# A change to a kernel

A Trainium2 kernel in Tile. Each change is traced through the code before it is run; then its result is given, and at the end why.

## The inputs

From the reference program:

~~~python
D_MODEL = 1024
BATCH = 1
SEQ = 256
DEPTH = 1
DEC_BATCH = 1
DEC_SEQ = 256
PAST_LEN = 128
N_META = 16
GRID_W = 64
CONV_WIDTH = 512
CONV_GROUPS = 8
CONV_KERNEL = 3
N_HEADS = 8
N_KV_HEADS = 2
Q_PER_KV = N_HEADS // N_KV_HEADS
HEAD_DIM = 64
AXIS_DIM = HEAD_DIM // 2
ROPE_THETA = 10000.0
Q_BLOCK = 128
ATTN_WIDTH = N_HEADS * HEAD_DIM
KV_WIDTH = N_KV_HEADS * HEAD_DIM
MIX_WIDTH = CONV_WIDTH + ATTN_WIDTH
IN_WIDTH = 3 * CONV_WIDTH + ATTN_WIDTH + 2 * KV_WIDTH
IN_SPLITS = [CONV_WIDTH, 2 * CONV_WIDTH, 3 * CONV_WIDTH,
             3 * CONV_WIDTH + ATTN_WIDTH, 3 * CONV_WIDTH + ATTN_WIDTH + KV_WIDTH]
PEER_HEADS = 8
PEER_NKEYS = 128
PEER_EXPERTS = PEER_NKEYS * PEER_NKEYS
PEER_QDIM = 256
PEER_HALF = PEER_QDIM // 2
PEER_TOPK = 16
PEER_CHUNK = 256
EPS = 1e-6
kernel_name = 'hymba_conv_gqa_peer_encoder'
_drawn_inputs = setup_inputs
def setup_inputs(seed: int = 0) -> dict:
    key = jax.random.key(seed)
    ks = jax.random.split(key, 16)
    nrm = jax.random.normal
    f32 = jnp.float32
    return {
        'x_prompt': nrm(ks[0], (BATCH, SEQ, D_MODEL), f32),
        'x_sample': nrm(ks[1], (DEC_BATCH, DEC_SEQ, D_MODEL), f32),
        'meta_tokens': nrm(ks[2], (N_META, D_MODEL), f32),
        'norm_mix_g': 1.0 + 0.05 * nrm(ks[3], (DEPTH, D_MODEL), f32),
        'w_in': nrm(ks[4], (DEPTH, D_MODEL, IN_WIDTH), f32) * D_MODEL ** -0.5,
        'conv_w': nrm(ks[5], (DEPTH, CONV_KERNEL, CONV_WIDTH), f32) * CONV_KERNEL ** -0.5,
        'q_norm_g': 1.0 + 0.05 * nrm(ks[6], (DEPTH, HEAD_DIM), f32),
        'k_norm_g': 1.0 + 0.05 * nrm(ks[7], (DEPTH, HEAD_DIM), f32),
        'conv_out_g': 1.0 + 0.05 * nrm(ks[8], (DEPTH, CONV_WIDTH), f32),
        'attn_out_g': 1.0 + 0.05 * nrm(ks[9], (DEPTH, ATTN_WIDTH), f32),
        'w_out': nrm(ks[10], (DEPTH, MIX_WIDTH, D_MODEL), f32) * MIX_WIDTH ** -0.5,
        'norm_ffn_g': 1.0 + 0.05 * nrm(ks[11], (DEPTH, D_MODEL), f32),
        'peer_wq': nrm(ks[12], (DEPTH, D_MODEL, PEER_HEADS * PEER_QDIM), f32) * D_MODEL ** -0.5,
        'peer_subkeys': nrm(ks[13], (DEPTH, PEER_HEADS, 2, PEER_NKEYS, PEER_HALF), f32) * PEER_HALF ** -0.5,
        'peer_u': nrm(ks[14], (DEPTH, PEER_EXPERTS, D_MODEL), f32) * D_MODEL ** -0.5,
        'peer_v': nrm(ks[15], (DEPTH, PEER_EXPERTS, D_MODEL), f32) * 0.25,
    }
def setup_inputs(seed=0):
    import zlib
    import numpy as np
    out = dict(_drawn_inputs(seed))
    spreads = {}
    factors = {}
    for name, (base, spread) in spreads.items():
        noise = np.random.default_rng([zlib.crc32(name.encode()), seed]).standard_normal(out[name].shape)
        drawn = base * np.exp(spread * noise) if base else spread * noise
        out[name] = __import__('jax').numpy.asarray(drawn.astype(out[name].dtype))
    for name, factor in factors.items():
        out[name] = (out[name] * factor).astype(out[name].dtype)
    return out
~~~

## The kernel

This version passes the check below. Parts that the changes do not touch are left out, as marked.

~~~python
from contextlib import ExitStack
import concourse.bass as bass
import concourse.tile as tile
from concourse import mybir
from concourse.masks import make_identity
from concourse._compat import with_exitstack
F32 = mybir.dt.float32
F32R = mybir.dt.float32r
F16 = mybir.dt.float16
U32 = mybir.dt.uint32
AF = mybir.ActivationFunctionType
ALU = mybir.AluOpType
AX = mybir.AxisListType
PSUM = bass.MemoryType.PSUM
DRAM = bass.MemoryType.DRAM
P = 128
D = 1024
NC = 8
NT = 4
SEQ = 256
NM = 16
LK = NM + SEQ
EPS = 1e-6
NEG = -3.0e38
KTOP = 16
PH = 8
STARTS = [0, 16, 24, 29, 33, 36, 38, 40, 42, 43, 44, 45, 46, 47, 48, 49]
NCAND = 50
TD = 384
GSH = float(2 ** 14)
ST = 64
NST = TD // ST
JG = 8
OC = 8
RA = 56
RPH = 3
RPD = 3
HB = {"u": 2, "v": 3}
RB = {"u": 2, "v": 3}
GP2 = 0
GBUF = 5
GEND = 2
GLA = 2
WF = 3.0
@with_exitstack
def encoder_layer(ctx: ExitStack, tc: tile.TileContext, xp, xs_, meta, vec, w_in, w_out, wq,
                  skT, qkg, gffn, rope, iota16, dec, u_t, u_n, v_n, yp, ys, tap=None):
    nc = tc.nc
    act = nc.scalar
    dve = nc.vector
    pool = nc.gpsimd
    pe = nc.tensor
    if tap is None:
        tap = lambda *a: None
    def sb(name, bufs, side="left"):
        return tc.tile_pool(name=name, bufs=bufs, side=side, reuse_waits="tile")
    def ps(name, bufs):
        return tc.tile_pool(name=name, bufs=bufs, space=PSUM, reuse_waits="tile")
    cst = ctx.enter_context(sb("cst", 1))
    drm = ctx.enter_context(tc.tile_pool(name="drm", bufs=1, space=DRAM))
    h = cst.tile([P, NT, D], F32, name="h")
    def load_x(t):
        nc.sync.dma_start(h[:, t, :], (xp, xs_)[t // 2][(t % 2) * P:(t % 2 + 1) * P, :])
    load_x(0)
    ident = cst.tile([P, P], F32, name="ident")
    make_identity(nc, ident)
    ident16 = cst.tile([P, P], F16, name="ident16")
    dve.tensor_copy(ident16, ident)
    vecs = cst.tile([P, 36], F32, name="vecs")
    gmix = vecs[:, 0:8]
# ... lines 71 to 74 left out
    xg = cst.tile([P, D], F32, name="xg")
    mhalf = cst.tile([P, 16], F32, name="mhalf")
    pool.memset(mhalf, -0.5)
    NTD = TD // P
    T0 = NT - NTD
    def rms_scale(stats, src, col, tmp):
        act.activation(tmp, src, AF.Square, accum_out=stats[:, col:col + 1])
    def rsqrt(out, stats, n, scale):
        dve.tensor_scalar(stats, stats, scale, EPS, op0=ALU.mult, op1=ALU.add)
        pool.tensor_tensor(out, stats, mhalf[:stats.shape[0], :n], op=ALU.pow)
    def split_ps(hi, lo, psrc, g):
        act.activation(hi, psrc, AF.Copy, scale=g)
        dve.scalar_tensor_tensor(lo, psrc, g, hi.bitcast(F32), op0=ALU.mult, op1=ALU.subtract)
    with ExitStack() as p1:
        wp = p1.enter_context(sb("wp", 2))
        cat = p1.enter_context(sb("cat", 1))
        catT = [cat.tile([P, NC, 512], F32R, name=f"catT{i}") for i in range(2)]
# ... lines 92 to 97 left out
        def weights(src, s, eng, pool_=None):
            raw = wp.tile([P, NC, 256], F32, tag="wraw", name="wraw")
            eng.dma_start(raw, src[:, s])
            hi = wp.tile([P, NC, 256], F32R, tag="whi", name="whi")
            lo = wp.tile([P, NC, 256], F32R, tag="wlo", name="wlo")
            act.activation(hi, raw, AF.Copy)
            dve.tensor_tensor(lo, raw, hi.bitcast(F32), op=ALU.subtract)
            return hi, lo
        p1x = ExitStack()
        xtp = p1x.enter_context(sb("xtp", 1))
        xT = [xtp.tile([P, NC, 2, LK], F32R, name=f"xT{i}") for i in range(2)]
# ... lines 109 to 111 left out
        mt = tmp.tile([P, D], F32, tag="pr", name="mt", bufs=1)[:NM]
# ... lines 113 to 115 left out
        qg = one.tile([P, 4, 64], F32, name="qg")
        nc.sync.dma_start(qg, bass.AP(tensor=qkg.tensor, offset=qkg.offset, ap=[[0, P], [64, 4], [1, 64]]))
        rp = tmp.tile([P, 2, 2, 64], F32, tag="yn", name="rp")
        nc.sync.dma_start(rp, rope)
        def norm_x(t, ss):
            stat = tmp.tile([P, 1], F32, tag="stat", name="stat")
            rsqrt(stat, ss, 1, 1.0 / D)
            x = tmp.tile([P, D], F32, tag="xs", name="xs")
            dve.tensor_scalar(x, h[:, t, :], stat, None, op0=ALU.mult)
            return x
        def norm_T(dst, x, g):
            for c4 in range(2):
                pt = pst.tile([P, 4, P], F32, tag="tr", name="pt")
                for cc in range(4):
                    c = 4 * c4 + cc
                    pe.transpose(pt[:, cc, :], x[:, c * P:(c + 1) * P], ident)
                for cc in range(4):
                    c = 4 * c4 + cc
                    split_ps(dst(0, c), dst(1, c), pt[:, cc], g[:, c:c + 1])
        ss1 = tmp.tile([P, NT], F32, tag="ss1", name="ss1")
        for t in range(NT):
            sq = tmp.tile([P, D], F32, tag="sq", name="sq", bufs=1)
            rms_scale(ss1, h[:, t, :], t, sq)
            norm_T(lambda i, c: xT[i][:, c, t // 2, NM + (t % 2) * P:NM + (t % 2 + 1) * P], norm_x(t, ss1[:, t:t + 1]), gmix)
            if t == 1:
                mstat = one.tile([NM, 2], F32, name="mstat")
                sq = tmp.tile([P, D], F32, tag="sq", name="sq", bufs=1)
# ... lines 143 to 145 left out
                pm = pst.tile([P, NC, NM], F32, tag="tr", name="pm")
                for c in range(NC):
                    pe.transpose(pm[:, c, :], mt[:, c * P:(c + 1) * P], ident[:NM, :NM])
                mg = tmp.tile([P, NC, NM], F32, tag="kd", name="mg")
                dve.tensor_tensor(mg, pm, gmix[:, :, None].to_broadcast([P, NC, NM]), op=ALU.mult)
                for s in range(2):
                    act.activation(xT[0][:, :, s, 0:NM], mg, AF.Copy)
                    dve.tensor_tensor(xT[1][:, :, s, 0:NM], mg, xT[0][:, :, s, 0:NM].bitcast(F32), op=ALU.subtract)
        tap("xT0", xT[0].bitcast(F32))
        tap("xT1", xT[1].bitcast(F32))
        rt = one.tile([P, 2, 4, 64], F32, name="rt")
# ... lines 157 to 159 left out
        qT = one.tile([P, 4, 512], F32, tag="qT", name="qT")
        kT = one.tile([P, 2, 2, LK], F32, name="kT")
        v_sb = one.tile([P, NT, P], F32, name="v_sb")
        vm = one.tile([NM, P], F32, name="vm")
        vblk = one.tile([P, 8, 64], F32, name="vblk")
        pool.memset(vblk, 0.0)
        def mm3(out, st_, mv, lo_first=False):
            n = 0
            for c in range(NC):
                for a, b in ((0, 0), (0, 1), (1, 0)):
                    pe.matmul(out, st_(a, c), mv(b, c), start=(n == 0), stop=(n == 3 * NC - 1))
                    n += 1
        def normrope(pq, nh, qt, kind, name):
            n = nh * 64
            view = pq.rearrange("p (h d) -> p h d", d=64)
            sq = tmp.tile([P, D], F32, tag="sq", name="sq", bufs=1)
            act.activation(sq[:, :n], pq, AF.Square)
            stat = tmp.tile([P, 8], F32, tag="qst", name="qst")
            dve.tensor_reduce(stat[:, :nh], sq[:, :n].rearrange("p (h d) -> p h d", d=64), axis=AX.X, op=ALU.add)
            rsqrt(stat[:, 4:4 + nh], stat[:, :nh], nh, 1.0 / 64)
            a = tmp.tile([P, nh, 64], F32, tag="ra", name="ra")
            b = tmp.tile([P, nh, 64], F32, tag="rb", name="rb")
            dve.tensor_tensor(a, view, rt[:, qt:qt + 1, kind, :].to_broadcast([P, nh, 64]), op=ALU.mult)
            v5 = pq.rearrange("p (h a f d) -> p h a f d", a=2, f=2, d=16)
            b5 = b.rearrange("p h (a f d) -> p h a f d", a=2, f=2)
            s5 = rt[:, qt:qt + 1, kind + 1, :].rearrange("p o (a f d) -> p o a f d", a=2, f=2)
# ... lines 186 to 189 left out
            dve.tensor_tensor(a, a, stat[:, 4:4 + nh, None].to_broadcast([P, nh, 64]), op=ALU.mult)
            return a
        def k_T(a, rows, dst):
            pk = pst.tile([P, 2, P], F32, tag="tr", name="pk")
            for kv in range(2):
                kd = tmp.tile([P, 2, 64], F32, tag="kd", name="kd")
                dve.tensor_copy(kd[:rows], a[:rows, kv:kv + 1, :].to_broadcast([rows, 2, 64]))
                pe.transpose(pk[:, kv, :rows], kd[:rows].rearrange("p a d -> p (a d)"), ident[:rows, :rows])
            for d_ in dst:
                act.activation(d_, pk[:, :, :rows], AF.Copy)
        w2 = w_kv
        for t in (0, 1, -1, 2, 3):
            pk = psm.tile([P, 256], F32, tag="mm", name="pkv")
            if t < 0:
                mm3(pk, lambda a, c: xT[a][:, c, 0, 0:P], lambda b, c: w2[b][:, c, :])
                sq = tmp.tile([P, D], F32, tag="sq", name="sq", bufs=1)
                act.activation(sq[:NM, :P], pk[:NM, :P], AF.Square)
                stat = tmp.tile([P, 8], F32, tag="qst", name="qst")
                dve.tensor_reduce(stat[:NM, :2], sq[:NM, :P].rearrange("p (h d) -> p h d", d=64), axis=AX.X, op=ALU.add)
                rsqrt(stat[:NM, 4:6], stat[:NM, :2], 2, 1.0 / 64)
                a = tmp.tile([P, 4, 64], F32, tag="ra", name="ra")
# ... lines 211 to 213 left out
                k_T(a, NM, [kT[:, :, 0, 0:NM], kT[:, :, 1, 0:NM]])
                act.activation(vm, pk[:NM, P:256], AF.Copy)
                for hd in range(8):
                    nc.sync.dma_start(vblk[hd * NM:(hd + 1) * NM, hd, :], vm[:, (hd // 4) * 64:(hd // 4) * 64 + 64])
            else:
                s, qt = t // 2, t % 2
                mm3(pk, lambda a, c: xT[a][:, c, s, NM + qt * P:NM + (qt + 1) * P], lambda b, c: w2[b][:, c, :])
                a = normrope(pk[:, :P], 2, qt, 2, "k")
                k_T(a, P, [kT[:, :, s, NM + qt * P:NM + (qt + 1) * P]])
                act.activation(v_sb[:, t, :], pk[:, P:256], AF.Copy)
        for sl in range(2):
            hi, lo = weights(w_in, 1 + sl, nc.sync)
            w2 = (hi, lo)
            for t in range(NT):
                s, qt = t // 2, t % 2
                pq = psm.tile([P, 256], F32, tag="mm", name="pq")
                mm3(pq, lambda a, c: xT[a][:, c, s, NM + qt * P:NM + (qt + 1) * P], lambda b, c: w2[b][:, c, :])
                a = normrope(pq, 4, qt, 0, "q")
                pt = pst.tile([P, 2, P], F32, tag="tr", name="ptq")
                av = a.rearrange("p h d -> p (h d)")
                for i in range(2):
                    pe.transpose(pt[:, i, :], av[:, i * P:(i + 1) * P], ident)
                act.activation(qT[:, 2 * sl:2 * sl + 2, t * P:(t + 1) * P], pt, AF.Copy, scale=0.125)
        tap("qT", qT)
        tap("kT", kT)
        tap("vblk", vblk)
        def attention(t):
            s = t // 2
            pr = tmp.tile([P, 8, LK], F32, tag="pr", name="pr", bufs=1)
            sm = tmp.tile([P, 4, 8], F32, tag="sm", name="sm")
            pv = psv.tile([P, 8, 64], F32, tag="pv", name="pv")
            for hd in range(8):
                o = (hd % 2) * 64
                psc = pss.tile([P, LK], F32, tag="sc", name="psc")
                pe.matmul(psc, qT[o:o + 64, hd // 2, t * P:(t + 1) * P], kT[o:o + 64, hd // 4, s, :], start=True, stop=True)
                dve.tensor_reduce(sm[:, 1, hd:hd + 1], psc, axis=AX.X, op=ALU.max, negate=True)
                act.activation(pr[:, hd, :], psc, AF.Exp, bias=sm[:, 1, hd:hd + 1],
                               accum_out=sm[:, 2, hd:hd + 1])
            pmt = pst.tile([P, P], F32, tag="tr", name="pmt")
            prm = tmp.tile([P, 8, NM], F32, tag="prm", name="prm")
            dve.tensor_copy(prm, pr[:, :, 0:NM])
            pe.transpose(pmt, prm.rearrange("p h m -> p (h m)"), ident)
            pms = tmp.tile([P, P], F32, tag="pms", name="pms")
            act.activation(pms, pmt, AF.Copy)
            pe.matmul(pv.rearrange("p h d -> p (h d)"), pms, vblk.rearrange("p h d -> p (h d)"),
                      start=True, stop=False, skip_group_check=True)
            for h2 in range(4):
                pt = pst.tile([P, 2, 2, P], F32, tag="tr", name="ptp")
                for a in range(2):
                    for b in range(2):
                        pe.transpose(pt[:, a, b, :], pr[:, 2 * h2 + a, NM + b * P:NM + (b + 1) * P], ident)
                pT = tmp.tile([P, 2, 2, P], F32, tag="pT", name="pT")
                act.activation(pT, pt, AF.Copy)
                for b in range(2):
                    for a in range(2):
                        hd = 2 * h2 + a
                        kv = hd // 4
                        pe.matmul(pv[:, hd, :], pT[:, a, b, :], v_sb[:, 2 * s + b, kv * 64:(kv + 1) * 64],
                                  start=False, stop=(b == 1), skip_group_check=True)
            return pv, sm
        def attention_out(t, pv, sm):
            sq = tmp.tile([P, D], F32, tag="sq", name="sq", bufs=1)
            act.activation(sq[:, :512], pv, AF.Square)
            st2 = tmp.tile([P, 4, 8], F32, tag="st2", name="st2")
            dve.tensor_reduce(st2[:, 0], sq[:, :512].rearrange("p (h d) -> p h d", d=64), axis=AX.X, op=ALU.add)
            dve.reciprocal(st2[:, 1], sm[:, 2])
            dve.tensor_tensor(st2[:, 0], st2[:, 0], st2[:, 1], op=ALU.mult)
            dve.tensor_tensor(st2[:, 0], st2[:, 0], st2[:, 1], op=ALU.mult)
            rsqrt(st2[:, 2], st2[:, 0], 8, 1.0 / 64)
            dve.tensor_tensor(st2[:, 3], st2[:, 2], st2[:, 1], op=ALU.mult)
            yn = tmp.tile([P, 8, 64], F32, tag="yn", name="yn")
            dve.tensor_tensor(yn, pv, st2[:, 3, :, None].to_broadcast([P, 8, 64]), op=ALU.mult)
            pt = pst.tile([P, 4, P], F32, tag="tr", name="pty")
            ynf = yn.rearrange("p h d -> p (h d)")
            for i in range(4):
                pe.transpose(pt[:, i, :], ynf[:, i * P:(i + 1) * P], ident)
            for i in range(4):
                split_ps(catT[0][:, 4 + i, t * P:(t + 1) * P], catT[1][:, 4 + i, t * P:(t + 1) * P], pt[:, i, :], ag[:, i:i + 1])
        ones_b = one.tile([P, 2], F32, name="ones_b")
# ... lines 293 to 295 left out
        ycv = one.tile([P, 4, 512], F32, name="ycv")
        cst_ps = []
        wsl = {}
        def conv_w(n):
            sl = n // 2
            if sl not in wsl:
                wsl[sl] = weights(w_in, 3 + sl, nc.sync)
            return wsl[sl], (n % 2) * P
        def conv_chunk(i):
            cb = []
            for which in range(3):
                w2, o = conv_w(3 * i + which)
                for s in range(2):
                    n = 258 if which < 2 else 256
                    pc = psm.tile([P, 258], F32, tag="mm", name="pc")
                    mm3(pc[:, :n], lambda a, c: w2[a][:, c, o:o + P], lambda b, c: xT[b][:, c, s, LK - n:LK])
                    if which == 0:
                        cs = tmp.tile([P, 258], F32, tag="cs", name="cs")
                        act.activation(cs, pc, AF.Copy)
                        cb.append(cs)
                    elif which == 1:
                        u = tmp.tile([P, 258], F32, tag="u", name="u")
                        dve.tensor_tensor(u[:, 0:257], pc[:, 1:258], cb[s][:, 1:258], op=ALU.mult)
                        pool.memset(u[:, 257:258], 0.0)
                        y = tmp.tile([P, 256], F32, tag="cy", name="cy")
                        act.activation(y, u[:, 1:257], AF.Copy, scale=cw[:, i, 1:2])
                        dve.scalar_tensor_tensor(y, u[:, 0:256], cw[:, i, 0:1], y, op0=ALU.mult, op1=ALU.add)
                        dve.scalar_tensor_tensor(y, u[:, 2:258], cw[:, i, 2:3], y, op0=ALU.mult, op1=ALU.add)
                        cb[s] = y
                    else:
                        dve.tensor_tensor(ycv[:, i, s * SEQ:(s + 1) * SEQ], pc[:, :256], cb[s], op=ALU.mult)
        sel = one.tile([2, 2, 64], F32, name="sel")
        dve.tensor_copy(sel, ident[0:2, 0:2, None].to_broadcast([2, 2, 64]))
        def conv_norm(i):
            sq = tmp.tile([P, D], F32, tag="sq", name="sq", bufs=1)
            act.activation(sq[:, :512], ycv[:, i, :], AF.Square)
            pc = pst.tile([P, NT, 2], F32, tag="tr", name="pcs")
            for t in range(NT):
                pe.matmul(pc[:, t, :], sq[:, t * P:(t + 1) * P], ones_b, start=True, stop=True)
            cstat = tmp.tile([P, 2, NT, 2], F32, tag="cstat", name="cstat")
            dve.tensor_scalar(cstat[:, 0], pc, 1.0 / 64, EPS, op0=ALU.mult, op1=ALU.add)
            pool.tensor_tensor(cstat[:, 1], cstat[:, 0], mhalf[:, 0:8].rearrange("p (t a) -> p t a", a=2), op=ALU.pow)
            pcr = pst.tile([2, NT, P], F32, tag="tr", name="pcr")
            for t in range(NT):
                pe.transpose(pcr[:, t, :], cstat[:, 1, t, :], ident)
            crT = tmp.tile([2, 512], F32, tag="crT", name="crT", bufs=1)
            act.activation(crT, pcr.rearrange("p t q -> p (t q)"), AF.Copy)
            pb = pst.tile([P, 512], F32, tag="tr", name="pb")
            pe.matmul(pb, sel.rearrange("p a d -> p (a d)"), crT, start=True, stop=True)
            yn = tmp.tile([P, 512], F32, tag="yn", name="cyn")
            dve.scalar_tensor_tensor(yn, pb, cg[:, i:i + 1], ycv[:, i, :], op0=ALU.mult, op1=ALU.mult)
            act.activation(catT[0][:, i, :], yn, AF.Copy)
            dve.tensor_tensor(catT[1][:, i, :], yn, catT[0][:, i, :].bitcast(F32), op=ALU.subtract)
        for i in range(4):
            o = attention(i)
            if i:
                conv_norm(i - 1)
            conv_chunk(i)
            attention_out(i, *o)
        conv_norm(3)
        tap("catT0", catT[0].bitcast(F32))
        tap("catT1", catT[1].bitcast(F32))
        p1x.close()
        ss2 = one.tile([P, NT, 4], F32, name="ss2")
        for sl in range(4):
            w2 = weights(w_out, sl, nc.sync)
            for t in range(NT):
                po = psm.tile([P, 256], F32, tag="mm", name="po")
                mm3(po, lambda a, c: catT[a][:, c, t * P:(t + 1) * P], lambda b, c: w2[b][:, c, :])
                hs = h[:, t, sl * 256:(sl + 1) * 256]
                dve.tensor_tensor(hs, po, hs, op=ALU.add)
                sq = tmp.tile([P, D], F32, tag="sq", name="sq", bufs=1)
                act.activation(sq[:, :256], hs, AF.Square, accum_out=ss2[:, t, sl:sl + 1])
        tap("h", h)
        gf = one.tile([P, D], F32, tag="qT", name="gf")
# ... lines 371 to 374 left out
        xn0 = [xz.tile([P, NC, P], F32R, name=f"xz{i}") for i in range(2)]
        xf = [xnp.tile([P, NC, TD], F32R, name=f"xn{i}") for i in range(2)]
        for t in range(NT):
            sst = tmp.tile([P, 2], F32, tag="sst", name="sst")
            dve.tensor_reduce(sst[:, 0:1], ss2[:, t], axis=AX.X, op=ALU.add)
            rsqrt(sst[:, 1:2], sst[:, 0:1], 1, 1.0 / D)
            x = xg if t < T0 else tmp.tile([P, D], F32, tag="xs", name="xs")
            dve.scalar_tensor_tensor(x, h[:, t, :], sst[:, 1:2], gf, op0=ALU.mult, op1=ALU.mult)
            for c4 in range(2):
                pt = pst.tile([P, 4, P], F32, tag="tr", name="pt")
                for cc in range(4):
                    c = 4 * c4 + cc
                    pe.transpose(pt[:, cc, :], x[:, c * P:(c + 1) * P], ident)
                sl = slice(4 * c4, 4 * c4 + 4)
                o = (t - T0) * P
                hi, lo = (xn0[i][:, sl, :] if t < T0 else xf[i][:, sl, o:o + P] for i in range(2))
                act.activation(hi, pt, AF.Copy)
                dve.tensor_tensor(lo, pt, hi.bitcast(F32), op=ALU.subtract)
    selp = ctx.enter_context(sb("sel", 1))
    gate_all = selp.tile([P, NT, P], F32, name="gate_all")
    idx_i = selp.tile([P, NT, P], F16, name="idx_i")
    idx_j = selp.tile([P, NT, P], F16, name="idx_j")
    eidx = selp.tile([P, P], U32, name="eidx")
    pS = ctx.enter_context(ps("pS", 2))
    upool = ctx.enter_context(sb("upool", 2))
    apool = ctx.enter_context(sb("apool", 3))
    gdram = drm.tile([NST, P, P, ST], F32, name="gdram")
    rdram = drm.tile([P, RA, TD], F32, name="rdram")
    pe_mark = [None]
    def table(pool_, raw, j, kind, src):
        if j // 2 not in raw:
            r = pool_.tile([P, 2, D], F32, tag=kind + "raw", name=kind + "raw", bufs=RB[kind])
            nc.sync.dma_start(r, src[:, (j // 2) * 2:(j // 2) * 2 + 2])
            raw[j // 2] = r
        r = raw[j // 2][:, j % 2, :]
        hi = pool_.tile([P, D], F32R, tag=kind + "hi", name=kind + "hi", bufs=HB[kind])
        lo = pool_.tile([P, D], F32R, tag=kind + "lo", name=kind + "lo", bufs=HB[kind])
        act.activation(hi, r, AF.Copy)
        dve.tensor_tensor(lo, r, hi.bitcast(F32), op=ALU.subtract)
        return hi, lo
    uraw = {}
    def s_block(j):
        w2 = table(upool, uraw, j, "u", u_t)
        p = pS.tile([P, TD], F32, tag="S", name="pSj")
        n = 0
        for c in range(NC):
            for a, b in ((0, 0), (0, 1), (1, 0)):
                i = pe.matmul(p, w2[a][:, c * P:(c + 1) * P], xf[b][:, c, :], start=(n == 0), stop=(n == 3 * NC - 1))
                n += 1
        pe_mark[0] = i
        gl = apool.tile([P, TD], F32, tag="gl", name="gl")
        act.activation(gl, p, AF.Gelu)
        return gl
    ra_next = [0]
    def ra_block():
        j = ra_next[0]
        ra_next[0] += 1
        gl = s_block(j)
        act.dma_start(rdram[:, j, :], gl)
    GB = 16
    g_state = dict(u=0, v=0)
    pending = []
    def gather_issue():
        u, v = g_state["u"], g_state["v"]
        if u < P and u < v + 2 * GB:
            kind, k = "u", u
        elif v < P:
            kind, k = "v", v
        else:
            return
        g_state[kind] += 1
        r = ga.tile([P, D], F32, tag="g", name="grow")
        i = pool.indirect_dma_start(out=r, out_offset=None, in_=(u_n if kind == "u" else v_n),
                                    in_offset=bass.IndirectOffsetOnAxis(ap=eidx[:, k:k + 1], axis=0))
        if pe_mark[0] is not None:
            tc.add_manual_dep(i.ins, pe_mark[0].ins.name,
                              mybir.DependencyInfo(mybir.DependencyClass.Sync, mybir.DependencyReason.DATA),
                              reason="pace")
        pending.append((kind, k, r))
    def gather_use(n, after=None):
        for _ in range(min(n, len(pending))):
            kind, k, r = pending.pop(0)
            if kind == "u":
                i = dve.scalar_tensor_tensor(r, r, 1.0, xg, op0=ALU.mult, op1=ALU.mult, accum_out=dots[:, k:k + 1])
            else:
                i = dve.scalar_tensor_tensor(h[:, 0, :], r, aw[:, k:k + 1], h[:, 0, :], op0=ALU.mult, op1=ALU.add)
            if after is not None:
                tc.add_manual_dep(i.ins, after.ins.name,
                                  mybir.DependencyInfo(mybir.DependencyClass.NoSync, mybir.DependencyReason.DATA),
                                  reason="order")
            if kind == "u" and k % GB == GB - 1:
                sl = slice(k - GB + 1, k + 1)
                act.activation(aw[:, sl], dots[:, sl], AF.Gelu)
                dve.tensor_tensor(aw[:, sl], aw[:, sl], gate_all[:, 0, sl], op=ALU.mult)
    with ExitStack() as p2:
        psq = p2.enter_context(ps("psq", 2))
        psn = p2.enter_context(ps("psn", 2))
        psg = p2.enter_context(ps("psg", 2))
        with ExitStack() as p2a:
            tk = p2a.enter_context(sb("tk", 1))
            t2 = p2a.enter_context(sb("t2", 2))
            sk = tk.tile([P, 16, P], F32, name="sk")
            act.dma_start(sk, skT)
            dc = tk.tile([P, 3, 16, 16], F16, name="dc")
            act.dma_start(dc, dec)
            sv = tk.tile([P, NT, 16, KTOP], F32, name="sv")
            si = tk.tile([P, NT, 16, KTOP], U32, name="si")
            cv = tk.tile([P, NT, PH, KTOP], F32, name="cv")
            cp = tk.tile([P, NT, PH, KTOP], U32, name="cp")
            gs = tk.tile([P, NT, PH], F32, name="gs")
            scores = [tk.tile([P, NTD, P], F32, name=f"sc{i}") for i in range(16)]
            def top16(vals, idxs, src, n, tag):
                dve.max(vals[:, 0:8], src)
                dve.max_index(idxs[:, 0:8], vals[:, 0:8], src)
                s2 = t2.tile([P, n], F32, tag=tag, name=tag)
                dve.match_replace(s2, vals[:, 0:8], src, NEG)
                dve.max(vals[:, 8:16], s2)
                dve.max_index(idxs[:, 8:16], vals[:, 8:16], s2)
            def keys_top(hd, t):
                for hp in (2 * hd, 2 * hd + 1):
                    top16(sv[:, t, hp], si[:, t, hp], scores[hp][:, t - T0, :], P, "s2")
            def pairs_top(hd, ta, tb):
                n_t = tb - ta
                cd = t2.tile([P, NT, NCAND], F32, tag="cd", name="cd")[:, :n_t]
                s0 = sv[:, ta:tb, 2 * hd, :]
                s1 = sv[:, ta:tb, 2 * hd + 1, :]
                for a in range(5):
                    n = 16 // (a + 1)
                    o = STARTS[a]
                    dve.tensor_tensor(cd[:, :, o:o + n], s0[:, :, a:a + 1].to_broadcast([P, n_t, n]), s1[:, :, 0:n], op=ALU.add)
                dve.tensor_tensor(cd[:, :, 36:42].rearrange("p t (a b) -> p t a b", b=2),
                                  s0[:, :, 5:8, None].to_broadcast([P, n_t, 3, 2]),
                                  s1[:, :, None, 0:2].to_broadcast([P, n_t, 3, 2]), op=ALU.add)
                dve.tensor_tensor(cd[:, :, 42:50], s0[:, :, 8:16], s1[:, :, 0:1].to_broadcast([P, n_t, 8]), op=ALU.add)
                for t in range(ta, tb):
                    top16(cv[:, t, hd], cp[:, t, hd], cd[:, t - ta], NCAND, "c2")
            def gates(t):
                ge_ = gate_all[:, t].rearrange("p (h k) -> p h k", k=KTOP)
                dve.tensor_tensor(ge_, cv[:, t], cv[:, t, :, 0:1].to_broadcast([P, PH, KTOP]), op=ALU.subtract)
                act.activation(gate_all[:, t], gate_all[:, t], AF.Exp)
                dve.tensor_reduce(gs[:, t], ge_, axis=AX.X, op=ALU.add)
                dve.reciprocal(gs[:, t], gs[:, t])
                dve.tensor_tensor(ge_, ge_, gs[:, t, :, None].to_broadcast([P, PH, KTOP]), op=ALU.mult)
            def lookup(mask, tab2, out):
                w = t2.tile([P, PH, 16, 16], F16, tag="lk", name="lk", bufs=1)
                if tab2 is None:
                    dve.tensor_tensor(w.rearrange("p h a k -> p h (a k)"), mask.rearrange("p h a k -> p h (a k)"),
                                      dc[:, 1:2].rearrange("p o a k -> p o (a k)").to_broadcast([P, PH, 256]), op=ALU.mult)
                else:
                    dve.tensor_tensor(w.rearrange("p h a (k r) -> p (h a) k r", r=2),
                                      mask.rearrange("p h a (k r) -> p (h a) k r", r=2),
                                      tab2.rearrange("p h a r -> p (h a) r")[:, :, None, :].to_broadcast([P, PH * 16, 8, 2]),
                                      op=ALU.mult)
                n = 8
                while n > 1:
                    dve.tensor_tensor(w[:, :, 0:n, :], w[:, :, 0:n, :], w[:, :, n:2 * n, :], op=ALU.add)
                    n //= 2
                dve.tensor_tensor(out, w[:, :, 0, :], w[:, :, 1, :], op=ALU.add)
            def decode(t):
                s16 = t2.tile([P, 16, KTOP], F16, tag="s16", name="s16", bufs=1)
                dve.tensor_copy(s16, si[:, t])
                c16 = t2.tile([P, PH, KTOP], F16, tag="c16", name="c16", bufs=1)
                dve.tensor_copy(c16, cp[:, t])
                s4 = s16.rearrange("p (h q) k -> p h q k", q=2)
                di = t2.tile([P, PH, KTOP, 2], F16, tag="di", name="di", bufs=1)
                dj = t2.tile([P, PH, KTOP, 2], F16, tag="dj", name="dj", bufs=1)
# ... lines 541 to 544 left out
                mk = t2.tile([P, PH, 16, 16], F16, tag="mk", name="mk", bufs=1)
# ... lines 546 to 548 left out
                b16 = t2.tile([P, PH, KTOP], F16, tag="b16", name="b16", bufs=1)
                lookup(mk, None, b16)
                dve.tensor_tensor(b16, c16, b16, op=ALU.subtract)
                mk2 = t2.tile([P, PH, 16, 16], F16, tag="mk", name="mk2", bufs=1)
                dve.tensor_tensor(mk2, b16[:, :, None, :].to_broadcast([P, PH, 16, 16]),
                                  dc[:, 2:3].to_broadcast([P, PH, 16, 16]), op=ALU.is_equal)
                lookup(mk2, dj, idx_j[:, t].rearrange("p (h k) -> p h k", k=KTOP))
                if t < T0:
                    dve.scalar_tensor_tensor(eidx, idx_i[:, t], 128.0, idx_j[:, t], op0=ALU.mult, op1=ALU.add)
            with sb("wp2", 2) as wp:
                for hd in range(PH):
                    raw = wp.tile([P, NC, 256], F32, tag="wraw", name="qraw")
                    nc.sync.dma_start(raw, wq[:, hd])
                    hi = wp.tile([P, NC, 256], F32R, tag="whi", name="qhi")
                    lo = wp.tile([P, NC, 256], F32R, tag="wlo", name="qlo")
                    act.activation(hi, raw, AF.Copy)
                    dve.tensor_tensor(lo, raw, hi.bitcast(F32), op=ALU.subtract)
                    w2 = (hi, lo)
                    p0 = psg.tile([P, 256], F32, tag="g", name="p0")
                    n = 0
                    for c in range(NC):
                        for a, b in ((0, 0), (0, 1), (1, 0)):
                            pe.matmul(p0, xn0[a][:, c, :], w2[b][:, c, :], start=(n == 0), stop=(n == 3 * NC - 1))
                            n += 1
                    q0 = t2.tile([P, 256], F32, tag="q0", name="q0", bufs=1)
                    act.activation(q0, p0, AF.Copy)
                    p0t = psg.tile([P, 2, P], F32, tag="g", name="p0t")
                    for pp in range(2):
                        pe.transpose(p0t[:, pp, :], q0[:, pp * P:(pp + 1) * P], ident)
                    q0t = t2.tile([P, 2, P], F32, tag="q0t", name="q0t", bufs=1)
                    act.activation(q0t, p0t, AF.Copy)
                    p0s = psg.tile([P, 2, P], F32, tag="g", name="p0s")
                    for pp in range(2):
                        pe.matmul(p0s[:, pp, :], q0t[:, pp, :], sk[:, 2 * hd + pp, :], start=True, stop=True)
                    for pp in range(2):
                        top16(sv[:, 0, 2 * hd + pp], si[:, 0, 2 * hd + pp], p0s[:, pp, :], P, "s2")
                    pairs_top(hd, 0, T0)
                    for pp in range(2):
                        hp = 2 * hd + pp
                        pq = psq.tile([P, TD], F32, tag="q", name="pqq")
                        n = 0
                        for c in range(NC):
                            for a, b in ((0, 0), (0, 1), (1, 0)):
                                pe.matmul(pq, w2[a][:, c, pp * P:(pp + 1) * P], xf[b][:, c, :], start=(n == 0), stop=(n == 3 * NC - 1))
                                n += 1
                        qs = t2.tile([P, TD], F32, tag="qs", name="qs")
                        act.activation(qs, pq, AF.Copy)
                        pn = psn.tile([P, NTD, P], F32, tag="n", name="pn")
                        for t in range(NTD):
                            pe.matmul(pn[:, t, :], qs[:, t * P:(t + 1) * P], sk[:, hp, :], start=True, stop=True)
                        act.activation(scores[hp], pn, AF.Copy)
                ra_block()
                ra_block()
            xzp.__exit__(None, None, None)
            ga = ctx.enter_context(sb("ga", GBUF, "right"))
            dots = ga.tile([P, P], F32, name="dots", bufs=1)
            aw = ga.tile([P, P], F32, name="aw", bufs=1)
            for hd in range(PH):
                for t in range(T0, NT):
                    keys_top(hd, t)
                pairs_top(hd, T0, NT)
                for q in range(RPH):
                    ra_block()
                    if GP2 and q % GP2 == 0:
                        gather_use(1)
                        gather_issue()
            for t in range(T0, NT):
                gates(t)
            for t in (1, 2, 3, 0):
                if t < T0:
                    gates(t)
                decode(t)
# ... lines 621 to 628 left out
        io = og.tile([P, P], F16, name="io")
        act.dma_start(io, iota16)
        iv = io.rearrange("p (a r) -> p a r", r=2)
        v4 = lambda x: x.rearrange("p t (a r) -> p t a r", r=2)
        ra0 = ra_next[0]
        for s in range(NST):
            t = T0 + (s * ST) // P
            if (s * ST) % P == 0:
                pi = psn.tile([P, 2, P], F16, tag="n", name="pi")
                pe.transpose(pi[:, 0, :], idx_i[:, t], ident16)
                pe.transpose(pi[:, 1, :], idx_j[:, t], ident16)
                pg = psq.tile([P, P], F32, tag="q", name="pg")
                pe.transpose(pg, gate_all[:, t], ident)
                glf = og.tile([P, P], F32, tag="glf", name="glf", bufs=2)
                dup = og.tile([P, 4, P, 2], F16, tag="dup", name="dup", bufs=2)
# ... lines 644 to 648 left out
            gst = oh.tile([P, P, ST], F32, tag="gst", name="gst")
            for o in range(ST // OC):
                t0 = (s * ST) % P + o * OC
                oi = oh.tile([P, OC, P], F16, tag="oi", name="oi")
                oj = oh.tile([P, OC, P], F16, tag="oj", name="oj")
                gh = oh.tile([P, OC, P], F16, tag="gh", name="gh")
                gl = oh.tile([P, OC, P], F16, tag="gl16", name="gl16")
                sl4 = lambda k: dup[:, k, t0:t0 + OC, None, :].to_broadcast([P, OC, 64, 2])
                ib = iv[:, None, :, :].to_broadcast([P, OC, 64, 2])
                dve.tensor_tensor(v4(oi), sl4(0), ib, op=ALU.is_equal)
                dve.tensor_tensor(v4(oj), sl4(1), ib, op=ALU.is_equal)
                dve.tensor_tensor(v4(gh), v4(oj), sl4(2), op=ALU.mult)
                if (o % 4) < GLA:
                    for q in range(OC):
                        act.activation(gl[:, q, :], oj[:, q, :], AF.Copy, scale=glf[:, t0 + q:t0 + q + 1])
                else:
                    dve.tensor_tensor(v4(gl), v4(oj), sl4(3), op=ALU.mult)
                for q in range(OC // 4):
                    pg = psg.tile([P, 4, P], F32, tag="g", name="pgm")
                    for r in range(4):
                        k = 4 * q + r
                        pe.matmul(pg[:, r, :], oi[:, k, :], gh[:, k, :], start=True, stop=False)
                        pe.matmul(pg[:, r, :], oi[:, k, :], gl[:, k, :], start=False, stop=True)
                    tt = o * OC + 4 * q
                    act.activation(gst[:, :, tt:tt + 4].rearrange("p j t -> p t j"), pg, AF.Copy, scale=1.0 / GSH)
                want = ra0 + (RA - ra0) * (s * (ST // OC) + o + 1) // (NST * (ST // OC))
                while ra_next[0] < want:
                    ra_block()
                    if GP2 and ra_next[0] % GP2 == 0:
                        gather_use(1)
                        gather_issue()
            nc.sync.dma_start(gdram[s], gst)
    vp = ctx.enter_context(sb("vp", 2))
    gp = ctx.enter_context(sb("gp", 2))
    pacc = ctx.enter_context(ps("pacc", 1))
    acc = [[pacc.tile([P, 512], F32, name=f"acc{t}_{q}") for q in range(2)] for t in range(NTD)]
    vraw = {}
    vn3 = v_n.rearrange("(i j) d -> i j d", j=P)
    nra = RA // JG
    fresh = list(range(nra, P // JG))
    ra_g = list(range(nra))
    gorder = []
    while fresh or ra_g:
        k = -(-len(fresh) // (len(ra_g) + 1))
        for _ in range(k):
            gorder.append(fresh.pop(0))
        if ra_g:
            gorder.append(ra_g.pop(0))
    order = [g * JG + jj for g in gorder for jj in range(JG)]
    gls = {}
# ... lines 699 to 701 left out
    def prep(n):
        while ahead[0] < min(n, P):
            j = order[ahead[0]]
            ahead[0] += 1
            if j < RA:
                if j % 4 == 0:
                    r = gp.tile([P, 4, TD], F32, tag="rin", name="rin")
                    nc.sync.dma_start(r, rdram[:, j:j + 4, :])
                    rin[j // 4] = r
                gls[j] = rin[j // 4][:, j % 4, :]
            else:
                gls[j] = s_block(j)
# ... lines 714 to 716 left out
    total = 2 * P - g_state["u"] - g_state["v"]
    weight = [1.0 if j < RA else WF for j in order]
    wsum = sum(weight[:P - GEND])
    for step in range(P):
        j = order[step]
        g = j // JG
        if step % JG == 0:
            gt = gp.tile([P, NST, JG, ST], F32, tag="gt", name="gt")
# ... lines 725 to 728 left out
        v2 = table(vp, vraw, j, "v", vn3)
        gl = gls.pop(j)
        a = vp.tile([P, TD], F32, tag="a", name="a", bufs=2)
        dve.tensor_tensor(a.rearrange("p (s t) -> p s t", t=ST), gl.rearrange("p (s t) -> p s t", t=ST), gt[:, :, j % JG, :], op=ALU.mult)
        ah = vp.tile([P, TD], F32R, tag="ah", name="ah", bufs=3)
        al = vp.tile([P, TD], F32R, tag="al", name="al", bufs=3)
        act.activation(ah, a, AF.Copy)
        last_dve = dve.tensor_tensor(al, a, ah.bitcast(F32), op=ALU.subtract)
        first, last = step == 0, step == P - 1
        for t in range(NTD):
            for n, (x, y) in enumerate(((ah, 0), (ah, 1), (al, 0))):
                for q in range(2):
                    i = pe.matmul(acc[t][q], x[:, t * P:(t + 1) * P], v2[y][:, q * 512:(q + 1) * 512],
                                  start=first and n == 0, stop=last and n == 2, skip_group_check=True)
        pe_mark[0] = i
# ... lines 744 to 751 left out
        for _ in range(n):
# ... lines 753 to 766 left out
    def vecT(a):
        return a.reshape(-1, P).T
# ... lines 769 to 774 left out
    def wl(a):
        return c(a.reshape(NC, P, -1, 256).transpose(1, 2, 0, 3))
# ... lines 777 to 803 left out
def kernel(**inputs):
# ... lines 805 to 809 left out
    for name, a in layout(**inputs).items():
        a = np.ascontiguousarray(a)
        arrays["in_" + name] = a
        args[name] = nc.dram_tensor("in_" + name, a.shape, mybir.dt.from_np(a.dtype), kind="ExternalInput").ap()
    for name in ("yp", "ys"):
        args[name] = nc.dram_tensor("out_" + name, (SEQ, D), F32, kind="ExternalOutput").ap()
# ... lines 816 to 820 left out
~~~

## The check

Each version is built for the chip and then run in the instruction-level simulator with its race detector on. The run must end, and the outputs must be finite and agree with the reference within bounds. A version can fail by a data race, a semaphore race, a deadlock, NaN or inf, wrong values, a read of memory that it has not written, or a refusal by the build. The simulator fills memory that was never written with NaN and refuses most reads of bytes that still belong to an earlier tile. Tile gives a tile its slot at its first write; tiles of one tag take their slots in the order in which the code first writes them, while other ready work may be reordered; a deadlock over slots is found when the kernel is built.

## Change 1, to the kernel above

~~~diff
--- before.py
+++ after.py
@@ -32,7 +32,7 @@
 NST = TD // ST
 JG = 8
 OC = 8
-RA = 56
+RA = 64
 RPH = 3
 RPD = 3
 HB = {"u": 2, "v": 3}
@@ -40,7 +40,7 @@
 GP2 = 0
 GBUF = 5
 GEND = 2
-GLA = 2
+GLA = 1
 WF = 3.0
 @with_exitstack
 def encoder_layer(ctx: ExitStack, tc: tile.TileContext, xp, xs_, meta, vec, w_in, w_out, wq,
@@ -281,6 +281,8 @@
             dve.tensor_tensor(st2[:, 0], st2[:, 0], st2[:, 1], op=ALU.mult)
             rsqrt(st2[:, 2], st2[:, 0], 8, 1.0 / 64)
             dve.tensor_tensor(st2[:, 3], st2[:, 2], st2[:, 1], op=ALU.mult)
+            return pv, st2
+        def attention_fin(t, pv, st2):
             yn = tmp.tile([P, 8, 64], F32, tag="yn", name="yn")
             dve.tensor_tensor(yn, pv, st2[:, 3, :, None].to_broadcast([P, 8, 64]), op=ALU.mult)
             pt = pst.tile([P, 4, P], F32, tag="tr", name="pty")
@@ -335,6 +337,8 @@
             cstat = tmp.tile([P, 2, NT, 2], F32, tag="cstat", name="cstat")
             dve.tensor_scalar(cstat[:, 0], pc, 1.0 / 64, EPS, op0=ALU.mult, op1=ALU.add)
             pool.tensor_tensor(cstat[:, 1], cstat[:, 0], mhalf[:, 0:8].rearrange("p (t a) -> p t a", a=2), op=ALU.pow)
+            return cstat
+        def conv_fin(i, cstat):
             pcr = pst.tile([2, NT, P], F32, tag="tr", name="pcr")
             for t in range(NT):
                 pe.transpose(pcr[:, t, :], cstat[:, 1, t, :], ident)
@@ -346,13 +350,16 @@
             dve.scalar_tensor_tensor(yn, pb, cg[:, i:i + 1], ycv[:, i, :], op0=ALU.mult, op1=ALU.mult)
             act.activation(catT[0][:, i, :], yn, AF.Copy)
             dve.tensor_tensor(catT[1][:, i, :], yn, catT[0][:, i, :].bitcast(F32), op=ALU.subtract)
+        cs_ = ys_ = None
         for i in range(4):
             o = attention(i)
             if i:
-                conv_norm(i - 1)
+                conv_fin(i - 1, cs_)
+            ys_ = attention_out(i, *o)
             conv_chunk(i)
-            attention_out(i, *o)
-        conv_norm(3)
+            attention_fin(i, *ys_)
+            cs_ = conv_norm(i)
+        conv_fin(3, cs_)
         tap("catT0", catT[0].bitcast(F32))
         tap("catT1", catT[1].bitcast(F32))
         p1x.close()
@@ -555,6 +562,39 @@
                 lookup(mk2, dj, idx_j[:, t].rearrange("p (h k) -> p h k", k=KTOP))
                 if t < T0:
                     dve.scalar_tensor_tensor(eidx, idx_i[:, t], 128.0, idx_j[:, t], op0=ALU.mult, op1=ALU.add)
+            later = []
+            def late(n):
+                for _ in range(min(n, len(later))):
+                    later.pop(0)()
+            def q_proj(hp, w2, pp):
+                pq = psq.tile([P, TD], F32, tag="q", name="pqq")
+                n = 0
+                for c in range(NC):
+                    for a, b in ((0, 0), (0, 1), (1, 0)):
+                        pe.matmul(pq, w2[a][:, c, pp * P:(pp + 1) * P], xf[b][:, c, :], start=(n == 0), stop=(n == 3 * NC - 1))
+                        n += 1
+                qs = t2.tile([P, TD], F32, tag="qs", name="qs")
+                act.activation(qs, pq, AF.Copy)
+                later.append(lambda: key_scores(hp, qs))
+            def key_scores(hp, qs):
+                pn = psn.tile([P, NTD, P], F32, tag="n", name="pn")
+                for t in range(NTD):
+                    pe.matmul(pn[:, t, :], qs[:, t * P:(t + 1) * P], sk[:, hp, :], start=True, stop=True)
+                act.activation(scores[hp], pn, AF.Copy)
+            def tile0_T(q0, hd):
+                p0t = psg.tile([P, 2, P], F32, tag="g", name="p0t")
+                for pp in range(2):
+                    pe.transpose(p0t[:, pp, :], q0[:, pp * P:(pp + 1) * P], ident)
+                q0t = t2.tile([P, 2, P], F32, tag="q0t", name="q0t", bufs=1)
+                act.activation(q0t, p0t, AF.Copy)
+                later.append(lambda: tile0_scores(q0t, hd))
+            def tile0_scores(q0t, hd):
+                p0s = psg.tile([P, 2, P], F32, tag="g", name="p0s")
+                for pp in range(2):
+                    pe.matmul(p0s[:, pp, :], q0t[:, pp, :], sk[:, 2 * hd + pp, :], start=True, stop=True)
+                for pp in range(2):
+                    top16(sv[:, 0, 2 * hd + pp], si[:, 0, 2 * hd + pp], p0s[:, pp, :], P, "s2")
+                pairs_top(hd, 0, T0)
             with sb("wp2", 2) as wp:
                 for hd in range(PH):
                     raw = wp.tile([P, NC, 256], F32, tag="wraw", name="qraw")
@@ -572,31 +612,12 @@
                             n += 1
                     q0 = t2.tile([P, 256], F32, tag="q0", name="q0", bufs=1)
                     act.activation(q0, p0, AF.Copy)
-                    p0t = psg.tile([P, 2, P], F32, tag="g", name="p0t")
-                    for pp in range(2):
-                        pe.transpose(p0t[:, pp, :], q0[:, pp * P:(pp + 1) * P], ident)
-                    q0t = t2.tile([P, 2, P], F32, tag="q0t", name="q0t", bufs=1)
-                    act.activation(q0t, p0t, AF.Copy)
-                    p0s = psg.tile([P, 2, P], F32, tag="g", name="p0s")
-                    for pp in range(2):
-                        pe.matmul(p0s[:, pp, :], q0t[:, pp, :], sk[:, 2 * hd + pp, :], start=True, stop=True)
-                    for pp in range(2):
-                        top16(sv[:, 0, 2 * hd + pp], si[:, 0, 2 * hd + pp], p0s[:, pp, :], P, "s2")
-                    pairs_top(hd, 0, T0)
-                    for pp in range(2):
-                        hp = 2 * hd + pp
-                        pq = psq.tile([P, TD], F32, tag="q", name="pqq")
-                        n = 0
-                        for c in range(NC):
-                            for a, b in ((0, 0), (0, 1), (1, 0)):
-                                pe.matmul(pq, w2[a][:, c, pp * P:(pp + 1) * P], xf[b][:, c, :], start=(n == 0), stop=(n == 3 * NC - 1))
-                                n += 1
-                        qs = t2.tile([P, TD], F32, tag="qs", name="qs")
-                        act.activation(qs, pq, AF.Copy)
-                        pn = psn.tile([P, NTD, P], F32, tag="n", name="pn")
-                        for t in range(NTD):
-                            pe.matmul(pn[:, t, :], qs[:, t * P:(t + 1) * P], sk[:, hp, :], start=True, stop=True)
-                        act.activation(scores[hp], pn, AF.Copy)
+                    late(2)
+                    q_proj(2 * hd, w2, 0)
+                    later.append(lambda q0=q0, hd=hd: tile0_T(q0, hd))
+                    late(2)
+                    q_proj(2 * hd + 1, w2, 1)
+                late(9)
                 ra_block()
                 ra_block()
             xzp.__exit__(None, None, None)
@@ -609,9 +630,6 @@
                 pairs_top(hd, T0, NT)
                 for q in range(RPH):
                     ra_block()
-                    if GP2 and q % GP2 == 0:
-                        gather_use(1)
-                        gather_issue()
             for t in range(T0, NT):
                 gates(t)
             for t in (1, 2, 3, 0):
~~~

### Trace

1. The hunks in order.
 - `RA` 56→64: the `rdram` shape, the `want` pacing, `nra`, `fresh`, `gorder`, `order`, and the `j < RA` tests.
 - `GLA` 2→1: which engine writes `gl` (tag `gl16`) in the gate build.
 - `attention_out` now returns `pv, st2`. The new `attention_fin` holds `yn`, the transposes and the `catT[.][:, 4+i]` writes.
 - `conv_norm` returns `cstat`. The new `conv_fin` holds `pcr`, `crT`, `pb`, `yn` and the `catT[.][:, i]` writes.
 - The loop over `i` is reordered.
 - New `later`, `late`, `q_proj`, `key_scores`, `tile0_T`, `tile0_scores` touch tags `q`, `n`, `g` (PSUM) and `q0`, `q0t`, `qs`, `s2`, `cd`, `c2` (SBUF).
 - The `hd` loop body calls them, with `late(9)` at the end.
 - Two calls guarded by `GP2` are removed.

2. `RA`, producer side. `rdram` becomes [128, 64, 384] F32, 12,582,912 bytes in DRAM, small beside 24 GiB of HBM. Is every row 0..63 written? `want = ra0 + (RA - ra0) * (s * (ST // OC) + o + 1) // (NST * (ST // OC))`, with NST = 6 and ST//OC = 8. At s = 5, o = 7 this is ra0 + (64 - ra0)*48//48 = 64, so `while ra_next[0] < want` ends at 64 provided ra0 is at most 64. The printed calls give 2 before the key phase and 8*3 = 24 in it, 26 in all. The decode phase adds some in partly omitted lines; `RPD` is 3, and a larger `RA` only leaves more room. Rows 0..63 are all stored by `act.dma_start(rdram[:, j, :], gl)`.

3. `RA`, consumer side. nra = 64//8 = 8 and fresh = 8..15. First trip: k = -(-8//9) = 1, so group 8 then group 0. Second: fresh 7, ra_g 7, k = -(-7//8) = 1, so 9 then 1. A middle trip: fresh 4, ra_g 4, k = 1. Last: fresh 1, ra_g 1, k = -(-1//2) = 1, so 15 then 7. Both lists are then empty, giving 16 groups and 128 distinct values in `order`. `acc` starts at step 0 and stops at step 127, which still holds although the last group is now a stored one.

4. Does `rin` overrun its two slots? A stored group takes two loads, at j%4 == 0. Every stored group now lies between fresh ones, so at most two `rin` tiles belong to one group. The earlier order was 2 fresh, then single alternation, so a fresh-to-stored and a stored-to-fresh border is not a new shape. The lookahead given to `prep` is in omitted lines, and no printed line makes it depend on `RA`. `uraw` pairs are j//2; 64 is even, so row 63 closes pair 31 and row 64 opens pair 32. No pair is split between the phases. `vraw` pairs stay inside groups of 8.

5. `rdram` reads on `nc.sync` follow stores on the `act` queue. The Trainium skill (DMA page) says different queues are unordered without a completion wait; `rdram` is a tile of pool `drm`, so the framework tracks the write and the read and emits that wait. First stored row used is j = 0 at step 8, and its load is traced after all stores.

6. Gather pacing: `weight` has 64 entries of 1.0 and 64 of 3.0, and `wsum` leaves out the last two, both now weight 1.0, giving 64*3 + 62 = 254. It is computed from `order` and is positive. The use of it is partly left out, and the printed part contains no constant tied to 56.

7. `GLA`. `(o % 4) < 1` is true for o = 0, 4. For the others `dve.tensor_tensor(v4(gl), v4(oj), sl4(3), op=ALU.mult)` writes the full [P, 8, 128] tile. This was already the path for o = 2, 3, 6, 7, so `dup[:, 3]` is filled before it for the same token range. t0 runs 0..120 within `dup`. `glf` is F32 and `dup` F16; the product is rounded to F16 in either case. Closed.

8. Phase 1 loop, traced. i = 0: `attention(0)` gives pv, sm; no `conv_fin`; `attention_out(0)` reads pv, sm and gives `st2`; `conv_chunk(0)` writes `ycv[:, 0]`; `attention_fin(0)` reads pv and st2; `conv_norm(0)` reads `ycv[:, 0]`, which `conv_chunk(0)` wrote. i = 1: `attention(1)`, then `conv_fin(0, cs_)`. After i = 3, `conv_fin(3, cs_)` precedes `p1x.close()` and the `w_out` matmuls. Chunks 0..3 and attention rows 4..7 of `catT` are each written once.

9. Can a slot be held across an allocation of its own tag? `pv` lives through `conv_chunk(i)`, which in PSUM takes only tag `mm`; the next `pv` comes after `attention_fin(i)`. `st2` lives over the same span with no other `st2`. `cstat` now lives through `attention(i+1)`, and the next `cstat` is traced after `conv_fin(i)`. `sq` (one slot): `attention_out` finishes its reader `tensor_reduce` before `conv_norm` traces its own, whose readers are the four `ones_b` matmuls, traced at once. `crT` (one slot) is consumed by the `pb` matmul at once. `yn` is never held across another `yn`. Tag `tr`: each tile is read directly after its writes. Even single slots would suffice for the extended lives.

10. Names in the moved bodies: `attention_fin` uses `pv`, `st2`, `t`, all parameters; `conv_fin` uses `i`, `cstat`. The outer `o` is not the `o` of `conv_chunk`, a local there, so its lambdas are unaffected. `ys_` is distinct from `ys` and `xs_`.

11. PSUM during the wider gap: `pv` stays in its own bank. The PSUM page of the Trainium skill says `first_mm` clears bits for the whole bank and quadrants; `conv_chunk` groups sit in other live tiles, each in its own bank, and `pv` accumulation is complete before the gap.

12. The queue `later`. hd = 0: `late(2)` on an empty list; `q_proj(0)` appends K0; T0 appended; `late(2)` has min(2, 2) = 2, runs K0, runs T0, which appends S0. `q_proj(1)` appends K1: [S0, K1]. hd = 1: `late(2)` runs S0, K1, leaving []. `q_proj(2)`, T1, `late(2)`: K2, T1, leaving [S1]; then [S1, K3]. hd = 4 repeats this. hd = 7 ends with [S7, K15]. `late(9)` computes min(9, 2) = 2 once; does a task run there append one that is skipped? Only `tile0_T` appends a task, and neither S7 nor K15 does. All 16 `scores` and all 8 tile-0 selections are made.

13. Late binding: `lambda: key_scores(hp, qs)` closes over a parameter and a local of one `q_proj` call; `tile0_scores(q0t, hd)` likewise; T binds `q0=q0, hd=hd`. `w2` is used inside `q_proj` immediately, so weight slots are not held longer.

14. Slots here. `q0` (one): `q0` of hd = 1 is written after T0's transposes are traced. `q0t` (one): T1 is traced after S0. `qs` (two): at most one is outstanding when the next is made, since K0 runs before `q_proj(1)` and K1 before `q_proj(2)`. Tag `g` (two banks): order p0_0, p0t_0, p0_1, p0s_0, p0t_1; does p0_1 sit unread while p0s_0 waits? `act.activation(q0, p0, AF.Copy)` is traced before `late(2)`, so it frees. Its only need is the `q0` slot, released by T0. No cycle.

15. Reads downstream: `keys_top` reads `scores[hp]` after `late(9)`; `gates(0)` and `decode(0)` read `cv`, `cp`, `si` for tile 0 later still. `xn0` is last read by p0 of hd = 7, before `xzp.__exit__`.

16. Removed `GP2` block: with `GP2 = 0`, `if GP2 and ...` never ran. No tile shape in SBUF or PSUM grew, and every moved operand keeps its engine.

17. Weighing: no fault found. The riskiest new access is the deferred read of `q0t` and `qs` across heads; it is closed by the counts of `late(2)` and the empty queue after step 12. The remaining doubt is the omitted `prep` lookahead and gather pacing under the new `order`. The forecast is a pass.

Verdict before the run: it passes the check (chance of passing: 90 in 100).

### Result

The version passed the check.

## Why change 1 passed

A near version deadlocked:

~~~text
DeadlockException: Deadlock detected!
Tile q0t_3285 (needed by I-3286, InstActivation from kernel.py::589) is waiting for a slot of tag 'q0t' (without tag= or offset=, a tile's tag is its name) of pool 't2' (bufs=1); all of that tag's slots are held by q0t_3183.
Tile p0s_3347 (needed by I-3348, InstMatmult from kernel.py::594) is waiting for a slot of tag 'g' of pool 'psg' (bufs=2); all of that tag's slots are held by p0_3320, p0t_3282.
Tile q0_3345 (needed by I-3346, InstActivation from kernel.py::614) is waiting for a slot of tag 'q0' (without tag= or offset=, a tile's tag is its name) of pool 't2' (bufs=1); all of that tag's slots are held by q0_3243.
[cut]
~~~

From that version to this one:

~~~diff
--- before.py
+++ after.py
@@ -616,5 +616,5 @@
                     q_proj(2 * hd, w2, 0)
                     later.append(lambda q0=q0, hd=hd: tile0_T(q0, hd))
-                    late(1)
+                    late(2)
                     q_proj(2 * hd + 1, w2, 1)
                 late(9)
~~~

The place most easily broken is the one-slot `q0t` together with the two `g` banks. In the passing version `late(2)` sits at both places, so T_hd (`tile0_T`) runs in its own head. S_hd (`tile0_scores`) runs at the next head's first `late(2)`, before the next T. For every middle head the queue goes [S, K], [], [K, T], [S], [S, K].

With `late(1)` each head adds four tasks and removes at most three, so the backlog grows. Traced by hand, T3 runs in head 4 while S2 is still queued. S2 comes after head 5's `p0` and `q0`. That fits the message (the assignment to heads is a hand count):

- `q0t_3285` (T3) waits for `q0t_3183` (T2), which S2 reads.
- S2's `p0s_3347` waits for `g`, held by `p0_3320` (head 5) and `p0t_3282` (T3).
- `p0_3320` is drained by the write of `q0_3345`, which waits for `q0_3243` (head 4).
- That tile's reader is T4, queued behind S2; its own `p0t` takes a `g` slot after `p0s_3347`.

The deciding rule is given with the check: tiles of one tag take slots in the order in which the code first writes them, and a cycle is found at build. The message confirms it.

The trace in hindsight. The forecast was right. Steps 12 and 14 decided it: the queue is empty after each first `late(2)`, S0 precedes T1, and T0 is traced before the next `q0`. Recounted, the [S7, K15] tail, the 26 blocks, 254 and 12,582,912 bytes hold.

Step 4 is false in "Every stored group now lies between fresh ones": group 7 is last in `gorder`, after 15, as step 3 itself found. It changes nothing about the `rin` count of two tiles per group.

Steps 4 and 6 rested on the left-out lookahead and pacing lines, and step 5's time of the first `rdram` load depends on that lookahead. The pass settles those doubts for the build and the simulator; a chip was not run.

To carry over. When work is deferred through a queue drained by fixed counts, count the tasks added and removed per iteration over several iterations. Then check that each one-slot tile's last reader is still traced before the next tile of its tag is written.
